# A change to a kernel

A Trainium2 kernel in Tile. Each change is traced through the code before it is run; then its result is given, and at the end why.

## The inputs

From the reference program:

~~~python
D_MODEL = 1024
BATCH = 1
SEQ = 512
DEPTH = 2
HEAD_DIM = 64
HG_HEADS = 4
HG_WIDTH = HG_HEADS * HEAD_DIM
HG_CHUNK = 64
ATT_HEADS = 8
ATT_KV_HEADS = 2
ATT_WIDTH = ATT_HEADS * HEAD_DIM
ATT_KV_WIDTH = ATT_KV_HEADS * HEAD_DIM
WINDOW = 128
ROPE_THETA = 10000.0
SG_GROUPS = 4
SG_WIDTH = SG_GROUPS * HEAD_DIM
SG_CHUNK = 128
MIX_WIDTH = HG_WIDTH + ATT_WIDTH + SG_WIDTH
IN_SPLITS = (HG_WIDTH, HG_WIDTH, HG_WIDTH, HG_WIDTH,
             ATT_WIDTH, ATT_KV_WIDTH, ATT_KV_WIDTH,
             SG_WIDTH, SG_WIDTH)
IN_WIDTH = sum(IN_SPLITS)
D_FF = 2816
PLE_DIM = 256
N_NORMS = 8
EPS = 1e-6
MASK_VALUE = -1e30
LB_FLOOR = 1e-30
kernel_name = "hybrid_hgrn2_swa_sink_sgu_macaron"
_drawn_inputs = setup_inputs
def setup_inputs(seed: int = 0) -> dict:
    key = jax.random.key(seed)
    ks = jax.random.split(key, 20)
    def nrm(k, shape, scale):
        return jax.random.normal(k, shape, jnp.float32) * scale
    x = nrm(ks[0], (BATCH, SEQ, D_MODEL), 1.0)
    p = nrm(ks[1], (DEPTH, BATCH, SEQ, PLE_DIM), 1.0)
    positions = (jnp.arange(SEQ, dtype=jnp.int32)[None, :]
                 + jax.random.randint(ks[2], (BATCH, 1), 0, 1024, dtype=jnp.int32))
    return {
        "x": x,
        "p": p,
        "positions": positions,
        "norm_gains": 1.0 + nrm(ks[3], (DEPTH, N_NORMS, D_MODEL), 0.05),
        "w_in": nrm(ks[4], (DEPTH, D_MODEL, IN_WIDTH), D_MODEL ** -0.5),
        "w_out": nrm(ks[5], (DEPTH, MIX_WIDTH, D_MODEL), MIX_WIDTH ** -0.5),
        "ffn1_gate_up": nrm(ks[6], (DEPTH, D_MODEL, 2 * D_FF), D_MODEL ** -0.5),
        "ffn1_down": nrm(ks[7], (DEPTH, D_FF, D_MODEL), D_FF ** -0.5),
        "ffn2_gate_up": nrm(ks[8], (DEPTH, D_MODEL, 2 * D_FF), D_MODEL ** -0.5),
        "ffn2_down": nrm(ks[9], (DEPTH, D_FF, D_MODEL), D_FF ** -0.5),
        "hgrn_lb_logits": nrm(ks[10], (DEPTH, HG_WIDTH), 0.5),
        "hgrn_norm_gain": 1.0 + nrm(ks[11], (DEPTH, HEAD_DIM), 0.05),
        "attn_sinks": nrm(ks[12], (DEPTH, ATT_HEADS), 0.5),
        "sg_ln_gain": 1.0 + nrm(ks[13], (DEPTH, SG_WIDTH), 0.05),
        "sg_spatial_w": nrm(ks[14], (DEPTH, SG_GROUPS, SG_CHUNK, SG_CHUNK), SG_CHUNK ** -0.5),
        "sg_spatial_b": 1.0 + nrm(ks[15], (DEPTH, SG_GROUPS, SG_CHUNK), 0.1),
        "ple_proj": nrm(ks[16], (DEPTH, PLE_DIM, D_MODEL), PLE_DIM ** -0.5),
        "ple_gate": nrm(ks[17], (DEPTH, D_MODEL, D_MODEL), D_MODEL ** -0.5),
    }
def setup_inputs(seed=0):
    import zlib
    import numpy as np
    out = dict(_drawn_inputs(seed))
    spreads = {}
    factors = {'attn_sinks': 7.766, 'sg_ln_gain': 3.297, 'hgrn_norm_gain': 3.585}
    for name, (base, spread) in spreads.items():
        noise = np.random.default_rng([zlib.crc32(name.encode()), seed]).standard_normal(out[name].shape)
        drawn = base * np.exp(spread * noise) if base else spread * noise
        out[name] = __import__('jax').numpy.asarray(drawn.astype(out[name].dtype))
    for name, factor in factors.items():
        out[name] = (out[name] * factor).astype(out[name].dtype)
    return out
~~~

## The kernel

This version passes the check below. Parts that the changes do not touch are left out, as marked.

~~~python
import math
from contextlib import ExitStack, contextmanager
from functools import partial
import numpy as np
import concourse.bass as bass
import concourse.tile as tile
from concourse import mybir
from concourse._compat import with_exitstack
F32 = mybir.dt.float32
F32R = mybir.dt.float32r
I32 = mybir.dt.int32
U8 = mybir.dt.uint8
BF16 = mybir.dt.bfloat16
AF = mybir.ActivationFunctionType
ALU = mybir.AluOpType
AX = mybir.AxisListType
PSUM = bass.MemoryType.PSUM
P = 128
D = 1024
S = 512
NT = S // P
KD = D // P
DFF = 2816
KF = DFF // P
EPS = 1e-6
NLEV = 7
TINY = 1e-30
CUT = 2.0 ** -60
ALL = slice(None)
def shape_constants():
# ... lines 31 to 37 left out
    for lv in range(NLEV):
# ... lines 39 to 45 left out
        second = tt[(tt // s) % 2 == 1]
        for i, t in enumerate(second):
            base = t // (2 * s) * 2 * s
            lmask[base:base + s, lv, i] = 1
# ... lines 50 to 63 left out
def kernel_body(ctx: ExitStack, tc: tile.TileContext, a: dict, out: bass.AP, phases=None):
    nc = tc.nc
    seq = phases or [(l, f) for l in range(2) for f in ("ffn1", "mix", "ffn2", "ple")]
    const = ctx.enter_context(tc.tile_pool(name="const", bufs=1))
    dpool = ctx.enter_context(tc.tile_pool(name="dpool", bufs=1, space=bass.MemoryType.DRAM))
    hT_pool = ctx.enter_context(tc.tile_pool(name="hT", bufs=5))
    wpool = ctx.enter_context(tc.tile_pool(name="w", bufs=5))
    small = ctx.enter_context(tc.tile_pool(name="small", bufs=8))
    psum = ctx.enter_context(tc.tile_pool(name="psum", bufs=2, space=PSUM))
    bpool = ctx.enter_context(tc.tile_pool(name="boundary", bufs=1))
    upool = ctx.enter_context(tc.tile_pool(name="tiles", bufs=1))
    U_BUFS = {"r": 5, "h": 8}
    PHASE = {"ffn": {"u": (4, 1024), "s": (4, 1024), "x": (4, 1024), "z": (5, 1024)},
# ... lines 77 to 79 left out
    def open_phase(kind):
        cur.update(kind=kind, pool=tc.alloc_tile_pool(name=f"{kind}{len(cur)}", reuse_waits="tile"))
    def close_phase():
        cur["pool"].release()
    def ctile(name, shape, dt=F32, bufs=1):
        return const.tile(shape, dt, tag=name, name=name, bufs=bufs)
    PS_BUFS = {"pg": 2, "pm": 4, "pt": 2}
    def ps(name, tag):
        return psum.tile([P, 512], F32, tag=tag, name=name, bufs=PS_BUFS[tag])
    def ut(name, tag, dt=F32):
        if tag in U_BUFS:
            return upool.tile([P, 512], dt, tag=tag, name=name, bufs=U_BUFS[tag])
        n, w = PHASE[cur["kind"]][tag]
        return cur["pool"].tile([P, w], dt, tag=tag, name=name, bufs=n)
    def bt(name):
        return ut(name, "r")
    def sm(name, w=1, tag="n"):
        return small.tile([P, 8], F32, tag="sm" + tag, name=name)[:, :w]
    def load_const(name, src, shape=None, dt=F32):
        t = ctile(name, shape or list(src.shape), dt)
        nc.sync.dma_start(t[:], src)
        return t
    HN = [slice(0, 512), slice(512, 1024)]
    def tsl(t):
        return slice(t * P, (t + 1) * P)
    ident = load_const("ident", a["c_ident"])
    h = [[ut("h", "h") for _ in range(2)] for _ in range(NT)]
    mhalf = ctile("mhalf", [P, 8])
    nc.vector.memset(mhalf[:], -0.5)
    WST = 2
    newest = {}
    def split_lo(out_, in_, hi, eng=nc.vector):
        newest["lo"] = eng.tensor_tensor(out=out_, in0=in_, in1=hi.bitcast(F32), op=ALU.subtract)
    def cast_hi(out_, in_):
        newest["hi"] = nc.scalar.copy(out_, in_)
    @contextmanager
    def behind(marks):
        with ExitStack() as st:
            for x in marks or ():
                st.enter_context(tc.issue_after(x.ins))
            yield
    def marks():
        return newest["hi"], newest["lo"]
    def w_pair():
        return tuple(wpool.tile([P, 1024], F32R, tag=x, name=x) for x in ("whi", "wlo"))
    def load_w(view, k=None, utag=None, eng=nc.vector):
        st = wpool.tile([P, 1024], F32, tag="wst", name="wst", bufs=WST)
        nc.sync.dma_start(st[:].rearrange("p (a b) -> p a b", a=k) if k else st[:], view)
        if isinstance(utag, list):
            hi, lo = utag
        elif utag and PHASE[cur["kind"]][utag][1] == 1024:
            hi, lo = ut("uwh", utag, F32R), ut("uwl", utag, F32R)
        elif utag:
            his = [ut("uwh", utag, F32R) for _ in range(2)]
            los = [ut("uwl", utag, F32R) for _ in range(2)]
            for n in range(2):
                cast_hi(his[n][:], st[:, n * 512:(n + 1) * 512])
                split_lo(los[n][:], st[:, n * 512:(n + 1) * 512], his[n][:], eng)
            return lambda c, w=512: (his[c // 512][:, c % 512:c % 512 + w], los[c // 512][:, c % 512:c % 512 + w])
        else:
            hi, lo = w_pair()
        cast_hi(hi[:], st[:])
        split_lo(lo[:], st[:], hi[:], eng)
        return lambda c, w=512: (hi[:, c:c + w], lo[:, c:c + w])
    def pow_mhalf(v, w=1, tag="n"):
        r = sm("r", w, tag)
        nc.gpsimd.tensor_tensor(out=r, in0=v, in1=mhalf[:, :w], op=ALU.pow)
        return r
    def load_gain(l, i):
        g = []
        for n in range(2):
            g.append(bpool.tile([P, 512], F32, tag="gain", name=f"gain{l}{i}{n}", bufs=4))
            tc.keep_in_program_order(nc.sync.dma_start(g[n][:], a["norm_gains"][l, i:i + 1, HN[n]].to_broadcast([P, 512])))
        return g
    def post_tile(t, parts, g, scale):
        sums = sm("ssq", 2)
        tmp = [bt("tmp") for _ in range(2)]
        v = sm("v")
        for n in range(2):
            nc.scalar.activation(tmp[n][:], parts[n], AF.Square, scale=1.0 / 32, accum_out=sums[:, n:n + 1])
            if n:
                nc.vector.tensor_scalar(out=v, in0=sums[:, 0:1], scalar1=sums[:, 1:2], scalar2=EPS, op0=ALU.add, op1=ALU.add)
            nc.vector.scalar_tensor_tensor(out=tmp[n][:], in0=parts[n], scalar=scale, in1=g[n][:],
                                           op0=ALU.mult, op1=ALU.mult)
        r = pow_mhalf(v)
        for n in range(2):
            nc.vector.scalar_tensor_tensor(out=h[t][n][:], in0=tmp[n][:], scalar=r, in1=h[t][n][:],
                                     op0=ALU.mult, op1=ALU.add)
    def big(name):
        return hT_pool.tile([P, 4, S], F32R, tag="hT", name=name)
    def new_hT(name, by_tile):
        return by_tile, [big(f"{name}{i}") for i in range(4)]
    def hT_cut(hT, q, t):
        by_tile, x = hT
        if by_tile:
            return x[t][:, q, :].rearrange("p (j s) -> p j s", j=4), x[t][:, 2 + q, :].rearrange("p (j s) -> p j s", j=4)
        return x[q][:, :, tsl(t)], x[2 + q][:, :, tsl(t)]
    def pre_tile(t, g, hT, tag="pt", later=False):
        ss = sm("ss", 2)
        hn = [bt("hn") for _ in range(2)]
        for n in range(2):
            newest["sq"] = nc.scalar.activation(hn[n][:], h[t][n][:], AF.Square, scale=1.0 / 32, accum_out=ss[:, n:n + 1])
        v = sm("v")
        nc.vector.tensor_scalar(out=v, in0=ss[:, 0:1], scalar1=ss[:, 1:2], scalar2=EPS, op0=ALU.add, op1=ALU.add)
        r = pow_mhalf(v)
        for n in range(2):
            newest["hn"] = nc.vector.scalar_tensor_tensor(out=hn[n][:], in0=h[t][n][:], scalar=r, in1=g[n][:], op0=ALU.mult, op1=ALU.mult)
        def turn(tag=tag, pin=lambda x: x):
            for q in range(2):
                pt = ps("ptr", tag)
                for j in range(4):
                    pin(nc.tensor.transpose(pt[:, j * P:(j + 1) * P], hn[q][:, j * P:(j + 1) * P], ident[:]))
                p3 = pt[:].rearrange("p (j s) -> p j s", j=4)
                hi, lo = hT_cut(hT, q, t)
                nc.scalar.copy(hi, p3)
                nc.vector.tensor_tensor(out=lo, in0=p3, in1=hi.bitcast(F32), op=ALU.subtract)
        if later:
            return turn
        turn()
    def split_ps(pt, name, tag):
        hi, lo = tag if isinstance(tag, list) else (ut(name + "h", tag, F32R), ut(name + "l", tag, F32R))
        nc.scalar.copy(hi[:], pt)
        nc.vector.tensor_tensor(out=lo[:], in0=pt, in1=hi[:].bitcast(F32), op=ALU.subtract)
        return hi, lo
    def mm3(acc, lhs, rhs, first, last, pin=lambda x: x):
        (lh, ll), (rh, rl) = lhs, rhs
        pin(nc.tensor.matmul(acc, lh, rh, start=first, stop=False))
        pin(nc.tensor.matmul(acc, lh, rl, start=False, stop=False))
        pin(nc.tensor.matmul(acc, ll, rh, start=False, stop=last))
    def mm1(acc, lhs, rhs, x, first, last):
        nc.tensor.matmul(acc, lhs[x == 2], rhs[x == 1], start=first, stop=last)
    def cut(pair, sl):
        return pair[0][:, sl], pair[1][:, sl]
    def hT_k(hT, k, tok):
        by_tile, x = hT
        if by_tile:
            t, c = tok.start // P, slice(k % 4 * P, (k % 4 + 1) * P)
            return x[t][:, k // 4, c], x[t][:, 2 + k // 4, c]
        return x[k // 4][:, k % 4, tok], x[2 + k // 4][:, k % 4, tok]
    def in_order(ins):
        return tc.keep_in_program_order(ins)
    TAIL, TURN = 4, {4: 0, 6: 1}
    chains, turns = [], {}
    def turn(t, **kw):
        if t in turns:
            turns.pop(t)(**kw)
    FT = [0, 2]
    HALVES = [slice(0, 256), slice(256, 512)]
    def ffn(l, w_gu, w_down, i, ends, hook):
        def w_view(mp, gu, q):
            c0 = gu * DFF + mp * 256
            return w_gu[q * 512:(q + 1) * 512, c0:c0 + 256].rearrange("(k p) c -> p k c", p=P)
        def four(x):
            return x[:].rearrange("p (a b) -> p a b", a=4)
        open_phase("ffn")
        S = {x: [ut(f"S{x}{y}", "s" if x < 3 else "x", F32R) for y in "hl"] for x in (1, 2, 3, 4)}
        raw1 = [ut("wraw", "z") for _ in range(4)]
        first = [(ut("uwh", "u", F32R), ut("uwl", "u", F32R)) for _ in range(2)]
        w = {}
        for gu in range(2):
            for q in range(2):
                st = wpool.tile([P, 1024], F32, tag="wst", name="wst", bufs=WST)
                tc.keep_in_program_order(nc.sync.dma_start(four(st), w_view(0, gu, q)))
                hi, lo = first[q] if gu == 0 else w_pair()
                cast_hi(hi[:], st[:])
                split_lo(lo[:], st[:], hi[:], nc.gpsimd if gu == q == 0 and i == 0 else nc.vector)
                w[gu, q] = hi, lo
                if q and not gu:
                    yield marks()
        yield
        hT = hTs[i]
        turn(0)
        turn(1)
        def whole(half, q, staged=True):
            x = wpool.tile([P, 1024], F32, tag="wst", name="A32", bufs=WST) if staged else ut("A32", "z")
            hi, lo = (hT[1][y][:, :, HALVES[half]].bitcast(F32) for y in (q, 2 + q))
            nc.vector.tensor_tensor(out=four(x), in0=hi, in1=lo, op=ALU.add)
            return x
        def make(n, x, y, op, out):
            nc.vector.tensor_tensor(out=out[:], in0=x[:], in1=y[:], op=op)
            nc.scalar.copy(S[n][0][:], out[:])
        def low(n, x):
            split_lo(S[n][1][:], x[:], S[n][0][:])
        raws = {}
        def load_raw(mp):
            raws[mp] = raw1 if mp == 1 else [ut("wraw", "z" if mp % 2 else "u") for _ in range(4)] if mp < NMP else []
            for j, x in enumerate(raws[mp]):
                pin(nc.sync.dma_start(four(x), w_view(mp, j % 2, j // 2)))
        def split(x):
            hi, lo = w_pair()
            nc.scalar.copy(hi[:], x[:])
            split_lo(lo[:], x[:], hi[:])
            return hi, lo
        def sub(out, x, y):
            nc.vector.tensor_tensor(out=out[:], in0=x[:], in1=y[:], op=ALU.subtract)
        def operands(mp):
            b11, b12, b21, b22 = raws[mp]
            load_raw(mp + 1)
            yield split(b11)
            yield split(b21)
            sub(b11, b12, b11)
            yield split(b11)
            sub(b11, b22, b11)
            sub(b21, b21, b11)
            yield split(b11)
            sub(b12, b22, b12)
            yield split(b22)
            yield split(b12)
            yield split(b21)
        def moving(kind):
            if kind in S:
                hi, lo = S[kind]
                return lambda k: (hi[:, k * 256:(k + 1) * 256], lo[:, k * 256:(k + 1) * 256])
            half, q = kind
            tok = HALVES[half]
            return lambda k: (hT[1][q][:, k, tok], hT[1][2 + q][:, k, tok])
        A11, A12, A22 = (0, 0), (0, 1), (1, 1)
        MS = [("M1", A11), ("M2", A12), ("M5", 1), ("M6", 2), ("M3", 4), ("M7", 3), ("M4", A22)]
        NMP = KF // 2
        gd = [dpool.tile([P, 1024], F32, tag=f"gd{m}", name=f"gd{m}", bufs=2) for m in range(NMP)]
        def pin(ins):
            return tc.keep_in_program_order(ins)
        def product(acc, w, kind, fresh):
            mv = moving(kind)
            for m in range(2):
                for k in range(4):
                    (wh, wl), (ah, al) = w, mv(k)
                    c = slice(k * 256 + m * P, k * 256 + m * P + P)
                    for n, (x, y) in enumerate([(wh, ah), (wh, al), (wl, ah)]):
                        pin(nc.tensor.matmul(acc[:, m * 256:(m + 1) * 256], x[:, c], y, start=fresh and m == k == n == 0,
                                             stop=m == 1 and k == 3 and n == 2, skip_group_check=True))
        def stream():
            for mp in range(2, NMP):
                for (name, kind), w in zip(MS, operands(mp)):
                    yield mp, name, kind, w
        ahead, queue = stream(), []
        def prefetch(n=1):
            for _ in range(n):
                x = next(ahead, None)
                if x:
                    queue.append(x)
        def plain(acc, w, m, gu, tok):
            mms = [(k, x) for x in range(3) for k in range(KD)]
            for k, x in mms:
                hi, lo = w[gu, k // 4]
                c = slice((k % 4) * 256 + m * P, (k % 4) * 256 + m * P + P)
                pin(nc.tensor.matmul(acc[m, gu][:, tok], (hi if x < 2 else lo)[:, c], hT_k(hT, k, tok)[x == 1],
                                     start=(k, x) == mms[0], stop=(k, x) == mms[-1]))
        def store(mp, G):
            pin(nc.sync.dma_start(gd[mp][:], G[:]))
        acc = {(m, gu): ps(f"gu{m}{gu}", ("pg", "pm")[m]) for m in range(2) for gu in range(2)}
        def plain_out(m):
            sg = ut("sg", "r")
            nc.scalar.activation(sg[:], acc[m, 0][:], AF.Silu)
            nc.vector.tensor_tensor(out=sg[:], in0=acc[m, 1][:], in1=sg[:], op=ALU.mult)
            pin(nc.sync.dma_start(gd[0][:, m * 512:(m + 1) * 512], sg[:]))
        LOOK = 4
        st_ = {}
        def m2(x):
            return x[:].rearrange("p (m s) -> p m s", m=2)
        def g_half(G, half):
            return G[:].rearrange("p (m s) -> p m s", m=2)[:, :, HALVES[half]]
        def step(mp, name, kind, w):
            d = st_.setdefault(mp, {})
            if name in ("M1", "M2", "M5"):
                b = {"M1": "X", "M2": "Y", "M5": "Z"}[name]
                d[b] = ps(b, ("pg", "pt")[mp % 2] if b == "X" else "pm")
            bank = {"M2": "Y", "M5": "Z", "M3": "Z"}.get(name, "X")
            product(d[bank][:], w, kind, name in ("M1", "M2", "M5"))
            X, Y, Z = (d.get(x) for x in "XYZ")
            add = nc.vector.tensor_tensor
            if name == "M2":
                d["c11"] = ut("c11", "r")
                nc.scalar.copy(d["c11"][:], X[:])
                add(out=d["c11"][:], in0=Y[:], in1=d["c11"][:], op=ALU.add)
                nc.scalar.activation(d["c11"][:], d["c11"][:], AF.Silu)
            if name == "M5":
                d["c22"] = ut("c22", "r")
                nc.scalar.copy(d["c22"][:], Z[:])
            if name == "M6":
                d["c12"] = ut("c12", "r")
                nc.scalar.copy(d["c12"][:], X[:])
            if name == "M3":
                d["G"] = ut("g", "z") if mp > NMP - 3 else wpool.tile([P, 1024], F32, tag="wst", name="g", bufs=WST)
                add(out=d["c12"][:], in0=Z[:], in1=d["c12"][:], op=ALU.add)
                add(out=g_half(d["G"], 0), in0=m2(d["c12"]), in1=m2(d["c11"]), op=ALU.mult)
            if name == "M7":
                add(out=d["c22"][:], in0=X[:], in1=d["c22"][:], op=ALU.add)
            if name == "M4":
                sg = ut("sg", "r")
                nc.scalar.activation(sg[:], X[:], AF.Silu)
                add(out=g_half(d["G"], 1), in0=m2(sg), in1=m2(d["c22"]), op=ALU.mult)
                store(mp, d["G"])
        def mp1(name, w):
            step(1, name, dict(MS)[name], w)
        load_raw(1)
        b11, b12, b21, b22 = raws[1]
        with tc.manual_schedule(engines={mybir.EngineType.Activation, mybir.EngineType.DVE}):
            w1 = split(b11)
            w2 = split(b21)
            for gu in range(2):
                for m in range(2):
                    plain(acc, w, m, gu, HALVES[0])
                    if 2 * gu + m in FT:
                        turn(2 + FT.index(2 * gu + m), pin=pin)
            a21, a22 = whole(1, 0), whole(1, 1)
            make(1, a21, a22, ALU.add, a22)
            sub(b11, b12, b11)
            low(1, a22)
            w5 = split(b11)
            for gu in range(2):
                plain(acc, w, 0, gu, HALVES[1])
            plain_out(0)
            a11 = whole(0, 0, False)
            make(3, a11, a21, ALU.subtract, a21)
            make(2, a22, a11, ALU.subtract, a11)
            sub(b11, b22, b11)
            low(2, a11)
            for gu in range(2):
                plain(acc, w, 1, gu, HALVES[1])
            plain_out(1)
            load_raw(2)
            w6 = split(b11)
            mp1("M1", w1)
            sub(b21, b21, b11)
            a12 = whole(0, 1)
            make(4, a12, a11, ALU.subtract, a12)
            mp1("M2", w2)
            sub(b12, b22, b12)
            low(4, a12)
            w3 = split(b22)
            mp1("M5", w5)
            low(3, a21)
            w7 = split(b12)
            mp1("M6", w6)
            w4 = split(b21)
        prefetch(1)
        mp1("M3", w3)
        prefetch(1)
        mp1("M7", w7)
        held = (1, "M4", A22, w4)
        while True:
            prefetch(LOOK - len(queue))
            if not queue:
                break
            x = queue.pop(0)
            if x[:2] == (5, "M2"):
                hook(0)
            if x[1] == "M4" and x[0] < NMP - 1:
                held = x
                continue
            if x[1] == "M4":
                step(*held)
            step(*x)
            if x[1] == "M2" and x[0] < NMP - 1:
                step(*held)
        ORD = {0: "pt", 1: "pg", 2: "pm", 3: "pm"}
        accs = {}
        ws, gs = {}, {}
        def down(t, k):
            for n in range(2):
                if not k:
                    accs[t, n] = ps(f"acc{t}{n}", ORD[t])
                mm3(accs[t, n][:], cut(gs[k], tsl(t)), ws[k](n * 512), k == 0, False)
        for k in range(KF):
            if k == 4:
                gpost, npre = ends()
            if k == 6:
                hook(1)
            ws[k] = load_w(w_down[k * P:(k + 1) * P, :])
            if k % 2 == 0:
                gl, gh = ut("gl", "z", F32R), ut("gh", "z", F32R)
                nc.sync.dma_start(gl[:].bitcast(F32), gd[k // 2][:])
                nc.scalar.copy(gh[:], gl[:].bitcast(F32))
                nc.vector.tensor_tensor(out=gl[:], in0=gl[:].bitcast(F32), in1=gh[:].bitcast(F32), op=ALU.subtract)
            gs[k] = tuple(x[:, (k % 2) * 512:(k % 2 + 1) * 512] for x in (gh, gl))
            if k < KF - TAIL:
                for t in range(NT):
                    down(t, k)
        def parts(t):
            return [accs[t, n][:] for n in range(2)]
        for t in range(NT):
            tail = [(n, k) for n in range(2) for k in range(KF - TAIL, KF)]
            if t == NT - 1:
                early(i + 1)
                for e in range(2):
                    post_tile(e, parts(e), gpost, 0.5)
                    turns[e] = npre(e, later=True)
                tail.sort(key=lambda x: x[1])
            for u, (n, k) in enumerate(tail):
                mm3(accs[t, n][:], cut(gs[k], tsl(t)), ws[k](n * 512), False, k == KF - 1, pin)
                if t == NT - 1 and u in TURN and (u == 4 or seq[i + 1][1] == "mix"):
                    with behind(() if TURN[u] else (newest["sq"], newest["hn"])):
                        turn(TURN[u], tag=("pg", "pt")[TURN[u]], pin=pin)
        for t in (2, 3):
            chains.append((t, parts(t), gpost, 0.5, npre))
        close_phase()
    def mix_w(l, j):
        return a["w_in"][l][j * 256:(j + 1) * 256, 1792:].rearrange("(k p) c -> p k c", p=P), 2
    def ple_w(l, k):
        return a["ple_gate"][l, k * P:(k + 1) * P, :], None
    got = {}
    def early(i):
        l, f = seq[i]
        view = mix_w if f == "mix" else ple_w
        got[i] = []
        if f == "mix":
            x = big("w0")
            got[i].append(load_w(*view(l, 0), [x[:, y:y + 2, :].rearrange("p a b -> p (a b)") for y in (0, 2)]))
        got[i].append(load_w(*view(l, len(got[i]))))
    def ple(l, i, ends):
        open_phase("ple")
# ... lines 492 to 494 left out
        for j in range(2):
            nc.sync.dma_start(raw[j][:].rearrange("p (t c) -> p t c", t=2),
                              a["p"][l, 0, j * 256:(j + 1) * 256, :].rearrange("(t p) c -> p t c", p=P))
        wg = got[i]
        for k in range(1, KD):
            wg.append(load_w(*ple_w(l, k), (held["b"], held["c"][:2], held["c"][2:])[k - 1] if k < 4 else None))
            if k == 4:
                wp = [load_w(a["ple_proj"][l, x * P:(x + 1) * P, :], utag="a") for x in range(2)]
# ... lines 503 to 507 left out
        PT = [8, 2]
        pT = []
        def turn_p():
            for k in range(2):
                pt = ps("ppT", "pt")
                for t in range(NT):
                    nc.tensor.transpose(pt[:, tsl(t)], raw[t // 2][:, (t % 2) * 256 + k * P:(t % 2) * 256 + (k + 1) * P], ident[:])
                pT.append(split_ps(pt[:], "pT", held["q"][2 * k:2 * k + 2]))
        def embed(t, pj):
            for n in range(2):
                for k in range(2):
                    mm3(pj[n][:], cut(pT[k], tsl(t)), wp[k](n * 512), k == 0, k == 1)
        for t in range(NT):
            pj = [ps("pj", "pm") for n in range(2)]
            gt = [ps("gate", "pg") for n in range(2)]
            if t == NT - 1 and nturns[0]:
                nturns[0]()
            if t:
# ... lines 526 to 532 left out
            turn(t)
            for u, (n, k) in enumerate(steps):
                mm3(gt[n][:], hT_k(hT, k, tsl(t)), wg[k](n * 512), k == ks[0], k == ks[-1])
                if u == PT[0]:
                    turn(t + 1)
                    if not t:
                        turn_p()
                if t == NT - 1 and u == PT[1] and nturns[1]:
                    nturns[1]()
            if not t:
                embed(t, pj)
            if t < NT - 1:
                ys = []
                for n in range(2):
                    y = ut("y", "t") if t else ys0[n]
                    nc.scalar.activation(y[:], gt[n][:], AF.Sigmoid)
                    nc.vector.tensor_tensor(out=y[:], in0=pj[n][:], in1=y[:], op=ALU.mult)
                    ys.append(y[:])
                post_tile(t, ys, gpost, 1.0)
                nturns[t] = npre(t, later=True)
                if t == NT - 2 and nturns[t]:
                    turns[t] = nturns[t]
        def last():
            for n in range(2):
                y = bt("y")
                nc.scalar.activation(y[:], gt[n][:], AF.Sigmoid)
                nc.vector.tensor_tensor(out=pj[n][:], in0=pj[n][:], in1=y[:], op=ALU.mult)
            return [x[:] for x in pj]
        chains.append((NT - 1, last, gpost, 1.0, npre))
        close_phase()
    mixers = any(f == "mix" for _, f in seq)
    C = {}
    def mix_setup():
# ... lines 566 to 568 left out
        lm = ut("lmst", "r")
        nc.sync.dma_start(lm[:, :NLEV * 64], a["c_lmask"])
        nc.vector.tensor_copy(C["lmask"][:], lm[:, :NLEV * 64])
        C["spans"] = ctile("spans", [P, 8 * P], F32R)
        for i in range(2):
            st = ut("spst", "r")
            nc.sync.dma_start(st[:], a["c_spans"][:, i * 512:(i + 1) * 512])
            nc.vector.tensor_copy(C["spans"][:, i * 512:(i + 1) * 512], st[:])
        lb = ctile("lb", [P, 8, 4])
        lg = ctile("lg", [P, 4])
        nc.sync.dma_start(lg[:].rearrange("p (l c) -> p l c", l=2), a["hgrn_lb_logits"].rearrange("l (c p) -> p l c", p=P))
        mx, e, sm_, pr = ctile("lbm", [P, 2]), ctile("lbe", [P, 4]), ctile("lbs", [P, 2]), ctile("lbp", [P, 4])
        nc.vector.tensor_tensor(out=mx[:], in0=lg[:, 0:2], in1=lg[:, 2:4], op=ALU.max)
        for l in range(2):
            nc.vector.tensor_tensor(out=e[:, 2 * l:2 * l + 2], in0=lg[:, 2 * l:2 * l + 2], in1=mx[:], op=ALU.subtract)
        pl = nc.scalar.preload_act_table_set("natural_log_exp_and_others")
        with tc.issue_after(tc.keep_in_program_order(pl).ins):
            nc.scalar.activation(e[:], e[:], AF.Exp)
            nc.vector.tensor_tensor(out=sm_[:], in0=e[:, 0:2], in1=e[:, 2:4], op=ALU.add)
            nc.vector.reciprocal(sm_[:], sm_[:])
            for l in range(2):
                nc.vector.tensor_tensor(out=pr[:, 2 * l:2 * l + 2], in0=e[:, 2 * l:2 * l + 2], in1=sm_[:], op=ALU.mult)
            LB, A_, CC, CA, KD_, OM, T0, T1 = (lb[:, i, :] for i in range(8))
            nc.vector.tensor_tensor(out=LB[:, 0:2], in0=pr[:, 0:2], in1=pr[:, 0:2], op=ALU.subtract)
            nc.vector.tensor_tensor(out=LB[:, 2:4], in0=pr[:, 0:2], in1=pr[:, 2:4], op=ALU.add)
            nc.vector.tensor_tensor(out=LB[:, 2:4], in0=LB[:, 2:4], in1=pr[:, 0:2], op=ALU.subtract)
            nc.vector.tensor_scalar(out=T0, in0=LB, scalar1=TINY, scalar2=None, op0=ALU.max)
            nc.vector.tensor_tensor(out=KD_, in0=T0, in1=LB, op=ALU.subtract)
            nc.vector.tensor_scalar(out=T1, in0=T0, scalar1=1.0 / CUT, scalar2=1.0, op0=ALU.mult, op1=ALU.min)
            nc.vector.tensor_scalar(out=T0, in0=T0, scalar1=CUT, scalar2=None, op0=ALU.max)
            nc.scalar.activation(T0, T0, AF.Ln)
            nc.scalar.activation(T1, T1, AF.Ln)
            nc.vector.tensor_tensor(out=A_, in0=T0, in1=T1, op=ALU.add)
            nc.vector.tensor_scalar(out=OM, in0=LB, scalar1=-1.0, scalar2=1.0, op0=ALU.mult, op1=ALU.add)
            nc.vector.tensor_scalar(out=CC, in0=OM, scalar1=CUT, scalar2=None, op0=ALU.max)
            nc.scalar.activation(CC, CC, AF.Ln)
            nc.vector.tensor_tensor(out=CA, in0=CC, in1=A_, op=ALU.subtract)
        C["lb"] = dict(A=A_, c=CC, cA=CA, kd=KD_, om=OM)
        pi = ut("pi", "r", I32)
        nc.sync.dma_start(pi[:], a["positions"].to_broadcast([P, S]))
        ang = ut("ang", "r")
        nc.vector.tensor_copy(ang[:], pi[:])
# ... lines 611 to 617 left out
        MAGIC = 1.5 * 2 ** 23
        for nm, turn, off in (("sin", 0.0, 0.0), ("cos", 0.25, math.pi / 2)):
            tb = ctile(nm, [P, S])
            n_ = ut("nturn", "r")
            nc.vector.tensor_scalar(out=n_[:], in0=ang[:], scalar1=float(np.float32(1 / (2 * math.pi))), scalar2=turn, op0=ALU.mult, op1=ALU.add)
            nc.vector.tensor_scalar(out=n_[:], in0=n_[:], scalar1=MAGIC, scalar2=None, op0=ALU.add)
            nc.vector.tensor_scalar(out=n_[:], in0=n_[:], scalar1=MAGIC, scalar2=None, op0=ALU.subtract)
            src = ang
            for cst in (C1, C2, C3, C4):
                nc.vector.scalar_tensor_tensor(out=tb[:], in0=n_[:], scalar=-cst, in1=src[:], op0=ALU.mult, op1=ALU.add)
                src = tb
            if off:
                nc.vector.tensor_scalar(out=tb[:], in0=tb[:], scalar1=float(np.float32(off)), scalar2=None, op0=ALU.add)
            nc.vector.tensor_scalar(out=tb[:], in0=tb[:], scalar1=3.1415925, scalar2=-3.1415925, op0=ALU.min, op1=ALU.max)
            C[nm] = tb
        for nm in ("sin", "cos"):
# ... lines 634 to 638 left out
    def mix_params(l):
        d = {}
        d["sink"] = ctile("sink", [P, 8], bufs=2)
        nc.sync.dma_start(d["sink"][:], a["attn_sinks"][l:l + 1, :].to_broadcast([P, 8]))
        d["hgain"] = ctile("hgain", [P, 64], bufs=2)
        nc.sync.dma_start(d["hgain"][:], a["hgrn_norm_gain"][l:l + 1, :].to_broadcast([P, 64]))
        d["lng"] = ctile("lng", [P, 256])
        nc.sync.dma_start(d["lng"][:], a["sg_ln_gain"][l:l + 1, :].to_broadcast([P, 256]))
        d["sgb"] = ctile("sgb", [P, 4], bufs=2)
        nc.sync.dma_start(d["sgb"][:], a["sg_spatial_b"][l].rearrange("g t -> t g"))
        raw = ut("sgw", "r")
        nc.sync.dma_start(raw[:].rearrange("p (g s) -> p g s", g=4), a["sg_spatial_w"][l].rearrange("g t s -> t g s"))
        triu = ut("triu", "r")
        nc.sync.dma_start(triu[:, :P], a["c_triu"])
        pt = ps("wT", "pt")
        for g in range(4):
            nc.tensor.transpose(pt[:, tsl(g)], raw[:, tsl(g)], ident[:])
        d["wT"] = ctile("wT", [P, 512])
        nc.vector.tensor_tensor(out=d["wT"][:].rearrange("p (g s) -> p g s", g=4), in0=pt[:].rearrange("p (g s) -> p g s", g=4),
                                in1=triu[:, :P].unsqueeze(1).to_broadcast([P, 4, P]), op=ALU.mult)
        return d
    def mix(l, i, ends, prms):
        yield from mix_body(l, i, ends, prms)
    def mix_body(l, i_, ends, prms):
        W = a["w_in"][l]
        tt, stt, ts_ = nc.vector.tensor_tensor, nc.vector.scalar_tensor_tensor, nc.vector.tensor_scalar
        act = nc.scalar.activation
        def rows_cols(c0, in_l=0):
            return [load_w(W[j * 256:(j + 1) * 256, c0:c0 + 512].rearrange("(k p) c -> p k c", p=P), 2,
                           "e" if j < in_l else None) for j in range(4)]
        def cols(c0):
            return [load_w(W[q * 512:(q + 1) * 512, c0:c0 + 256].rearrange("(k p) c -> p k c", p=P), 4) for q in range(2)]
        def tok_gemm(w, t, name):
            acc = ps(name, "pg")
            turn(t)
            for k in range(KD):
                if k == 3:
                    turn(t + 1)
                mm3(acc[:], hT_k(hT, k, tsl(t)), w[k // 2]((k % 2) * 512), k == 0, k == KD - 1)
            return acc
        def chan_gemm(w, m, name):
            acc = ps(name, "pg")
            for k in range(KD):
                mm3(acc[:], w[k // 4]((k % 4) * 256 + m * P, P), hT_k(hT, k, ALL), k == 0, k == KD - 1)
            return acc
# ... lines 684 to 704 left out
        def lact(*args, **kw):
            with tc.issue_after(pl.ins):
                act(*args, **kw)
# ... lines 708 to 744 left out
        def gates(i):
            g, e = gt[i], ut("ge", "t")
            lact(e[:], g[:], AF.Abs)
            lact(e[:], e[:], AF.Exp, scale=-1.0)
            lact(e[:], e[:], AF.Ln, bias=1.0)
            stt(out=e[:], in0=g[:], scalar=0.0, in1=e[:], op0=ALU.min, op1=ALU.subtract)
            lact(e[:], e[:], AF.Exp)
            nc.gpsimd.tensor_tensor(out=g[:].rearrange("p (a d) -> p a d", d=64), in0=e[:].rearrange("p (a d) -> p a d", d=64),
                                    in1=prm["hgain"][:].unsqueeze(1).to_broadcast([P, 8, 64]), op=ALU.mult)
        def vtok(n):
            return vt[n // 2][:, (n % 2) * 256:(n % 2) * 256 + 256]
        oT = [dict() for _ in range(NT)]
        def sgu(n):
            pm = ps("sgm", "pt")
            for g in range(4):
                pin(nc.tensor.matmul(pm[:, g * 64:(g + 1) * 64], prm["wT"][:, tsl(g)], ug[n][:, 256 + g * 64:256 + (g + 1) * 64], start=True, stop=True))
            for g in range(4):
                gs = slice(g * 64, (g + 1) * 64)
                stt(out=ug[n][:, gs], in0=pm[:, gs], scalar=prm["sgb"][:, g:g + 1], in1=ug[n][:, gs], op0=ALU.add, op1=ALU.mult)
        def sg_out(i):
            pt = ps("sgT", "pt")
            for j in range(4):
                pin(nc.tensor.transpose(pt[:, tsl(j)], ug[2 * i + j // 2][:, tsl(j % 2)], ident[:]))
            o = split_ps(pt[:], "osg", "l")
            for j in range(4):
                oT[2 * i + j // 2][6 + j % 2] = cut(o, tsl(j))
        ogs = {}
        KENG = [nc.vector, nc.gpsimd]
        def hgrn(n, c, sh):
            TG = "th"
            E = []
# ... lines 776 to 794 left out
            K, Q = [], []
# ... lines 796 to 855 left out
        def hg_norm(i):
            og, sq = ogs[i], ut("sq", "t")
            o3, q3 = og[:].rearrange("p (a d) -> p a d", d=64), sq[:].rearrange("p (a d) -> p a d", d=64)
            act(sq[:], og[:], AF.Square)
            s8 = sm("s8", 8, "h")
            nc.vector.tensor_reduce(out=s8, in_=q3, axis=AX.X, op=ALU.add)
            ts_(out=s8, in0=s8, scalar1=1.0 / 64, scalar2=EPS, op0=ALU.mult, op1=ALU.add)
            r = pow_mhalf(s8, 8, "h")
            tt(out=og[:], in0=og[:], in1=gt[i][:], op=ALU.mult)
            tt(out=o3, in0=o3, in1=r.unsqueeze(2).to_broadcast([P, 8, 64]), op=ALU.mult)
        ohg = []
        def hg_out(i):
            pt = ps("hgT", "pt")
            for j in range(4):
                nc.tensor.transpose(pt[:, tsl(j)], ogs[i][:, tsl(j)], ident[:])
            if not i:
                ohg.append(big("ohg"))
            o = ohg[0][:, 2 * i, :], ohg[0][:, 2 * i + 1, :]
            nc.scalar.copy(o[0], pt[:])
            nc.vector.tensor_tensor(out=o[1], in0=pt[:], in1=o[0].bitcast(F32), op=ALU.subtract)
            for j in range(4):
                oT[2 * i + j // 2][j % 2] = cut(o, tsl(j))
        def sgu_pair(i):
            sgu(2 * i)
            sgu(2 * i + 1)
            sg_out(i)
        R0, R1 = slice(0, 64), slice(64, 128)
        kd, va, qr = [ut("kd", "p") for _ in range(2)], [], []
        def swap_halves(raw):
            sw = ut("sw", "r")
            for b in range(4):
                nc.sync.dma_start(sw[b * 32:b * 32 + 32, :], raw[(b ^ 1) * 32:(b ^ 1) * 32 + 32, :])
            return sw
        def rope(raw, sw, outs):
            t1 = ut("t1", "r")
            nc.gpsimd.tensor_tensor(out=t1[:], in0=raw[:], in1=C["cos"][:], op=ALU.mult)
            tt(out=raw[:], in0=sw[:], in1=C["sin"][:], op=ALU.mult)
            for rows, dst in outs:
                tt(out=dst[rows, :], in0=raw[rows, :], in1=t1[rows, :], op=ALU.add)
        def keys(raw, sw):
            rope(raw, sw, [(R0, kd[0]), (R1, kd[1])])
            nc.scalar.copy(kd[0][R1, :], kd[0][R0, :])
            nc.scalar.copy(kd[1][R0, :], kd[1][R1, :])
        def values_tok(raw, sw):
            pt = ps("avp", "pm")
            for n in range(NT):
                pin(nc.tensor.transpose(pt[:, tsl(n)], raw[:, tsl(n)], ident[:]))
            va.append(ut("va", "l"))
            nc.scalar.copy(va[0][:], pt[:])
        def query(raw, sw):
            q = ut("qr", "p")
            rope(raw, sw, [(ALL, q)])
            qr.append(q)
        fin = []
        LK = 7
# ... lines 911 to 920 left out
            def half_cols(c0):
                return [load_w(W[:, c0:c0 + P].rearrange("(k p) c -> p k c", p=P), KD)]
# ... lines 923 to 940 left out
        def pin(ins):
            return tc.keep_in_program_order(ins)
        def attention(n):
# ... lines 944 to 973 left out
            PT = {}
# ... lines 975 to 996 left out
        X = [3, 3, 2, 8, 4, 2]
        def go(k):
            for _ in range(k):
                next(fill, None)
# ... lines 1001 to 1037 left out
        for _ in fill:
# ... lines 1039 to 1042 left out
        def out_gemm(t, keep):
            acc = [ps("wo", ("pg", "pt")[t % 2]) for n in range(2)]
            keep.append([x[:] for x in acc])
            first = 5 if t == NT - 1 else 4
            for n, k in [(n, k) for k in ks[:first] for n in range(2)] + [(n, k) for n in range(2) for k in ks[first:]]:
                mm3(acc[n][:], oT[t][k], wo[k](n * 512), k == ks[0], k == ks[-1], pin)
                yield
        def load_h(t):
            h[t] = [ut("h", "h") for _ in range(2)]
            for n in range(2):
                nc.sync.dma_start(h[t][n][:], aways[i_][t][n][:])
        for t in range(NT):
            load_h(t)
        U = [5, 1, 11, 13, 4, 2]
# ... lines 1057 to 1082 left out
    PRE = {"ffn1": 0, "mix": 2, "ffn2": 4, "ple": 6}
    hTs, aways = {}, {}
    def make_pre(i):
        if i >= len(seq):
            def fin(t, later=False):
                for n in range(2):
                    nc.sync.dma_start(out[0, tsl(t), HN[n]], h[t][n][:])
# ... lines 1090 to 1095 left out
        away = [[dpool.tile([P, 512], F32, tag=f"away{t}{n}", name=f"away{t}{n}") for n in range(2)] for t in range(NT)]
        aways[i] = away
        def pre(t, tag="pt", later=False):
            todo_ = pre_tile(t, g, hTs[i], tag, later)
            for n in range(2):
                nc.scalar.dma_start(away[t][n][:], h[t][n][:])
            return todo_
        return pre
    def maker(i):
        def ends():
            l, f = seq[i]
            return load_gain(l, PRE[f] + 1), make_pre(i + 1)
        return ends
    prms = {}
    state = {"setup": not mixers}
    def hook_for(i):
        def hook(part):
            if i + 1 < len(seq) and seq[i + 1][1] == "mix":
                if part and not state["setup"]:
                    mix_setup()
                    state["setup"] = True
                if not part:
                    prms[i + 1] = mix_params(seq[i + 1][0])
        return hook
    def phase(i):
        l, f = seq[i]
        if f == "mix":
            return mix(l, i, maker(i), prms)
        if f == "ple":
            return ple(l, i, maker(i))
        return ffn(l, a[f + "_gate_up"][l], a[f + "_down"][l], i, maker(i), hook_for(i))
    def drain(gen):
        for _ in gen:
            pass
# ... lines 1130 to 1132 left out
    def load_x(t):
        for n in range(2):
            nc.sync.dma_start(h[t][n][:], a["x"][0, tsl(t), HN[n]])
# ... lines 1136 to 1149 left out
        todo = list(chains)
# ... lines 1151 to 1162 left out
_INS = ["x", "p", "positions", "norm_gains", "w_in", "w_out", "ffn1_gate_up", "ffn1_down", "ffn2_gate_up", "ffn2_down",
        "hgrn_lb_logits", "hgrn_norm_gain", "attn_sinks", "sg_ln_gain", "sg_spatial_w", "sg_spatial_b", "ple_proj", "ple_gate"]
def kernel(**inputs):
# ... lines 1166 to 1171 left out
    for name, arr in named.items():
        arrays[f"in_{name}_dram"] = arr
        aps[name] = nc.dram_tensor(f"in_{name}_dram", arr.shape, mybir.dt.from_np(arr.dtype), kind="ExternalInput").ap()
    o = nc.dram_tensor("out_0_dram", (1, S, D), F32, kind="ExternalOutput").ap()
# ... lines 1176 to 1180 left out
~~~

## The check

Each version is built for the chip and then run in the instruction-level simulator with its race detector on. The run must end, and the outputs must be finite and agree with the reference within bounds. A version can fail by a data race, a semaphore race, a deadlock, NaN or inf, wrong values, a read of memory that it has not written, or a refusal by the build. The simulator fills memory that was never written with NaN and refuses most reads of bytes that still belong to an earlier tile. Tile gives a tile its slot at its first write; tiles of one tag take their slots in the order in which the code first writes them, while other ready work may be reordered; a deadlock over slots is found when the kernel is built. The race detector takes semaphore waits and drains, with what follows from them, as order. Queue order serves between TensorE's matmuls and transposes, except in the row-tile case below; on another engine it does not order a compute instruction's write after an earlier compute instruction's read, whatever the distance. It also counts as data races, when nothing orders them, two engines on one PSUM bank and 32-partition quadrant, reads included; two matmuls from different row tiles of one tiling mode into one bank and quadrant; and two Pool instructions in which different Q7 cores both read or both write the same 16 partitions, the cores being counted from each operand's start partition. A wait on an engine's compute instruction covers its earlier compute instructions. Most reads of SBUF or PSUM bytes last written under another tensor's name are refused, padding included.

## Change 1, to the kernel above

~~~diff
--- before.py
+++ after.py
@@ -224,6 +224,7 @@
         if t in turns:
             turns.pop(t)(**kw)
     FT = [0, 2]
+    FAST = [4, 5, 6, 7, 8]
     HALVES = [slice(0, 256), slice(256, 512)]
     def ffn(l, w_gu, w_down, i, ends, hook):
         def w_view(mp, gu, q):
@@ -297,6 +298,7 @@
         MS = [("M1", A11), ("M2", A12), ("M5", 1), ("M6", 2), ("M3", 4), ("M7", 3), ("M4", A22)]
         NMP = KF // 2
         gd = [dpool.tile([P, 1024], F32, tag=f"gd{m}", name=f"gd{m}", bufs=2) for m in range(NMP)]
+        gsum = {m: dpool.tile([P, 1024], F32, tag=f"gs{m}", name=f"gs{m}", bufs=2) for m in FAST}
         def pin(ins):
             return tc.keep_in_program_order(ins)
         def product(acc, w, kind, fresh):
@@ -327,6 +329,13 @@
                                      start=(k, x) == mms[0], stop=(k, x) == mms[-1]))
         def store(mp, G):
             pin(nc.sync.dma_start(gd[mp][:], G[:]))
+        def sums(mp, G):
+            x = wpool.tile([P, 1024], F32, tag="wst", name="gsum", bufs=WST)
+            s2, s3, s1, s4 = (x[:, j * 256:(j + 1) * 256] for j in range(4))
+            a11, a21, a12, a22 = (G[:, j * 256:(j + 1) * 256] for j in range(4))
+            for o, y, z, op in ((s1, a21, a22, ALU.add), (s2, s1, a11, ALU.subtract), (s3, a11, a21, ALU.subtract), (s4, a12, s2, ALU.subtract)):
+                nc.vector.tensor_tensor(out=o, in0=y, in1=z, op=op)
+            pin(nc.sync.dma_start(gsum[mp][:], x[:]))
         acc = {(m, gu): ps(f"gu{m}{gu}", ("pg", "pm")[m]) for m in range(2) for gu in range(2)}
         def plain_out(m):
             sg = ut("sg", "r")
@@ -370,6 +379,8 @@
                 nc.scalar.activation(sg[:], X[:], AF.Silu)
                 add(out=g_half(d["G"], 1), in0=m2(sg), in1=m2(d["c22"]), op=ALU.mult)
                 store(mp, d["G"])
+                if mp in FAST:
+                    sums(mp, d["G"])
         def mp1(name, w):
             step(1, name, dict(MS)[name], w)
         load_raw(1)
@@ -418,6 +429,36 @@
         prefetch(1)
         mp1("M7", w7)
         held = (1, "M4", A22, w4)
+        ready, kept = [], {}
+        def halves(x):
+            return x[:, :512], x[:, 512:]
+        def prepare(j):
+            mp = FAST[j]
+            if not j:
+                kept["T"] = [ut("T", "u") for _ in range(2)]
+                kept["O"] = [ut("O", "u") for _ in range(2)] + [ut("O", "s") for _ in range(2)]
+                kept["Q"] = [ut("Q", "s") for _ in range(2)]
+            if j == 1:
+                kept["U"] = [ut("U", "x") for _ in range(2)]
+                kept["O"] += [ut("O", "x")]
+                kept["Q"] += [ut("Q", "x")]
+            e = wpool.tile([P, 1024], F32, tag="wst", name="wst", bufs=WST)
+            o, t, q = kept["O"][j], kept["T"][j % 2], halves(kept["Q"][j // 2])[j % 2]
+            pin(nc.sync.dma_start(e[:], w_down[2 * mp * P:(2 * mp + 1) * P, :]))
+            pin(nc.sync.dma_start(o[:], w_down[(2 * mp + 1) * P:(2 * mp + 2) * P, :]))
+            ga = split_g([(slice(0, 256), gd[mp][:, :256]), (slice(256, 1024), gsum[mp][:, :768])])
+            (b11, b12), (b21, b22), (t1, t2) = halves(e), halves(o), halves(t)
+            for x, y, z in ((t1, b12, b11), (t2, b22, t1), (b12, b22, b12), (q, b21, t2)):
+                nc.vector.tensor_tensor(out=x, in0=y, in1=z, op=ALU.subtract)
+            ready.append((ga, split(t), split(e)))
+        def split_g(cuts):
+            gl, gh = ut("gl", "z", F32R), ut("gh", "z", F32R)
+            for c, src in cuts:
+                pin(nc.sync.dma_start(gl[:, c].bitcast(F32), src))
+            w_ = slice(0, cuts[-1][0].stop)
+            nc.scalar.copy(gh[:, w_], gl[:, w_].bitcast(F32))
+            nc.vector.tensor_tensor(out=gl[:, w_], in0=gl[:, w_].bitcast(F32), in1=gh[:, w_].bitcast(F32), op=ALU.subtract)
+            return gh, gl
         while True:
             prefetch(LOOK - len(queue))
             if not queue:
@@ -425,41 +466,76 @@
             x = queue.pop(0)
             if x[:2] == (5, "M2"):
                 hook(0)
+            if x[:2] == (NMP - 1, "M7"):
+                prepare(0)
             if x[1] == "M4" and x[0] < NMP - 1:
                 held = x
                 continue
             if x[1] == "M4":
                 step(*held)
+                prepare(1)
             step(*x)
             if x[1] == "M2" and x[0] < NMP - 1:
                 step(*held)
         ORD = {0: "pt", 1: "pg", 2: "pm", 3: "pm"}
-        accs = {}
+        accs = {(t, n): ps(f"acc{t}{n}", ORD[t]) for t in (2, 3, 0, 1) for n in range(2)}
+        C11, C12, C21, C22 = ([accs[t, n] for t in ts] for ts in ((0, 1), (2, 3)) for n in range(2))
+        def three(acc, lhs, rhs, first, last):
+            (lh, ll), (rh, rl) = lhs, rhs
+            for x, (u, v) in enumerate(((lh, rh), (lh, rl), (ll, rh))):
+                pin(nc.tensor.matmul(acc, u, v, start=first and not x, stop=last and x == 2, skip_group_check=True))
+        def quarter(c, ga, ja, w, jw, start, stop=False):
+            for e in range(2):
+                three(c[e][:], cut(ga, slice(ja * 256 + e * P, ja * 256 + e * P + P)), cut(w, slice(jw * 512, jw * 512 + 512)), start, stop)
+        for j in range(len(FAST)):
+            if j == len(ready):
+                prepare(j)
+            ga, wt, we = ready[j]
+            m1 = (C11, ga, 0, we, 0, not j)
+            todo = [(C22, ga, 1, wt, 1, not j), (C21, ga, 2, we, 1, not j)]
+            todo = [m1] + todo if j == len(FAST) - 1 else todo + [m1]
+            for x in todo + [(C12, ga, 3, wt, 0, not j)]:
+                quarter(*x, j == len(FAST) - 1)
+        U, CC = ([x[:, :512], x[:, 512:]] for x in kept["U"])
+        for e in range(2):
+            nc.scalar.copy(U[e], C11[e][:])
+            nc.vector.tensor_tensor(out=U[e], in0=C22[e][:], in1=U[e], op=ALU.add)
+        for e in range(2):
+            nc.vector.tensor_tensor(out=CC[e], in0=C21[e][:], in1=U[e], op=ALU.add)
+        for e in range(2):
+            nc.vector.tensor_tensor(out=CC[e], in0=C12[e][:], in1=CC[e], op=ALU.add)
+        wq = {}
+        for j, mp in enumerate(FAST):
+            gb = split_g([(slice(0, 512), gd[mp][:, 512:]), (slice(512, 768), gsum[mp][:, 768:])])
+            wo_ = split(kept["O"][j])
+            if j % 2 == 0:
+                wq = split(kept["Q"][j // 2])
+            quarter(C11, gb, 0, wo_, 0, False)
+            quarter(C21, gb, 1, wq, j % 2, False)
+            quarter(C12, gb, 2, wo_, 1, False)
         ws, gs = {}, {}
+        KS = [2 * mp + x for mp in range(NMP) if mp not in FAST for x in range(2)]
         def down(t, k):
             for n in range(2):
-                if not k:
-                    accs[t, n] = ps(f"acc{t}{n}", ORD[t])
-                mm3(accs[t, n][:], cut(gs[k], tsl(t)), ws[k](n * 512), k == 0, False)
-        for k in range(KF):
-            if k == 4:
+                three(accs[t, n][:], cut(gs[k], tsl(t)), ws[k](n * 512), k == KS[0] and t > 1 and n == 1, False)
+        for u, k in enumerate(KS):
+            if u == 0:
                 gpost, npre = ends()
-            if k == 6:
+            if u == 1:
                 hook(1)
             ws[k] = load_w(w_down[k * P:(k + 1) * P, :])
             if k % 2 == 0:
-                gl, gh = ut("gl", "z", F32R), ut("gh", "z", F32R)
-                nc.sync.dma_start(gl[:].bitcast(F32), gd[k // 2][:])
-                nc.scalar.copy(gh[:], gl[:].bitcast(F32))
-                nc.vector.tensor_tensor(out=gl[:], in0=gl[:].bitcast(F32), in1=gh[:].bitcast(F32), op=ALU.subtract)
+                gh, gl = split_g([(slice(0, 1024), gd[k // 2][:])])
             gs[k] = tuple(x[:, (k % 2) * 512:(k % 2 + 1) * 512] for x in (gh, gl))
-            if k < KF - TAIL:
+            if u < len(KS) - TAIL:
                 for t in range(NT):
                     down(t, k)
         def parts(t):
+            for n in range(t < 2, 2):
+                nc.vector.tensor_tensor(out=accs[t, n][:], in0=accs[t, n][:], in1=(U, CC)[t > 1 and n][t % 2], op=ALU.add)
             return [accs[t, n][:] for n in range(2)]
         for t in range(NT):
-            tail = [(n, k) for n in range(2) for k in range(KF - TAIL, KF)]
+            tail = [(n, k) for n in range(2) for k in KS[-TAIL:]]
             if t == NT - 1:
                 early(i + 1)
                 for e in range(2):
@@ -467,7 +543,7 @@
                     turns[e] = npre(e, later=True)
                 tail.sort(key=lambda x: x[1])
             for u, (n, k) in enumerate(tail):
-                mm3(accs[t, n][:], cut(gs[k], tsl(t)), ws[k](n * 512), False, k == KF - 1, pin)
+                three(accs[t, n][:], cut(gs[k], tsl(t)), ws[k](n * 512), False, k == KS[-1])
                 if t == NT - 1 and u in TURN and (u == 4 or seq[i + 1][1] == "mix"):
                     with behind(() if TURN[u] else (newest["sq"], newest["hn"])):
                         turn(TURN[u], tag=("pg", "pt")[TURN[u]], pin=pin)
~~~

### Trace

1. Hunks in order.
- `FAST = [4..8]`; `gsum` adds five DRAM tiles.
- `sums`: one more `wst` tile, four DVE ops, a store; called after `store` at M4.
- `prepare`, `split_g`: T, O, Q, U from tags u, s, x; e from `wst`; gl, gh from z; two `split` pairs from whi/wlo.
- `prepare(0)` at (10, M7), `prepare(1)` at (10, M4), since NMP = 22 // 2 = 11.
- `accs` made up front; `three`, `quarter`; a first FAST loop, U/CC sums, a second FAST loop.
- KS = 0..7, 18..21, of which `down` runs over 0..7; `parts` adds into PSUM; the tail uses `three`.

2. Algebra. G is (m, s), so its quarters are m0-half0, m0-half1, m1-half0, m1-half1 = a11, a21, a12, a22. gsum holds [s2, s3, s1, s4]; ga = [a11, s2, s3, s1]; gb = [a12, a22, s4]. t = [T1 = b12-b11, T2 = b22-T1]; e becomes [b11, T3 = b22-b12]; q = b21-T2.
- First loop: C11 = P1, C22 = s2·T2 = P6, C21 = s3·T3 = P7, C12 = s1·T1 = P5.
- U = P1+P6; CC = P7+U+P5.
- Final C11 = P1 + a12·b21. C12 = P5 + s4·b22 + U. C21 = P7 + a22·q + U. C22 restarts at k = 0 (`t > 1 and n == 1`) and gets CC.
- `range(t < 2, 2)` adds U for n = 1 when t < 2; for t > 1, U for n = 0 and CC for n = 1. This is Winograd's form, and the comprehension gives C12 = accs[0..1, 1], C21 = accs[2..3, 0]. The values agree.

3. PSUM bits. `start` is `not j` for both e, each on its own [P, 512] bank. After the reads for U and CC, later matmuls without start add onto set bits; the Trainium skill, PSUM page, states a synchronised read in mid-group is allowed and that ScalarE/VectorE leave the bits alone. Each DVE op has one PSUM input, and the `parts` write is fp32. Nothing fails here.

4. Tag z (5 slots) near the end. raws[mp] is z for odd mp, u for even: raws[9] takes four z slots. `d["G"]` is z for mp > 8. Main-loop order: (10,M1), (10,M2) without the held step, since `x[0] < NMP - 1` is false, so (9,M4) stays held until (10,M4). G9 is first written at (9,M3) and lives until `store(9)`; G10 is written at (10,M3) and lives until `store(10)`. raws[9] is fully split by then. So before `prepare(0)` two slots are held.
- `prepare(0)` at (10,M7): gl, gh, making four slots. They live until the j = 0 quarters, which are pinned after all (10,·) products.
- `step(*held)` finishes G9 and stores it; that slot frees. Live: G10, gl0, gh0.
- `prepare(1)`: gl1, gh1, making five. It fits.
- `prepare(2)` needs two: G10 frees after its store, gl0/gh0 after j = 0. No cycle on z.

5. Tags whi/wlo (`wpool` bufs = 5 each). Which pairs are live? At the pop of (10,M7) the queue holds only (10,M4). Pairs: w(9,M4), w(10,M7), w(10,M4). `prepare(0)` adds wt0 and we0: five. The step (10,M7) frees one and `step(*held)` frees another. `prepare(1)` takes those two: w(10,M4), wt0, we0, wt1, we1. The two freed pairs are read by matmuls pinned ahead of everything that needs wt1, so this closes.

6. Tags u, s, x (4 slots each). At `prepare(0)` the u slots hold raws[10], whose last readers are the splits for M4, M7, M3, already traced. Does slot reuse wait on later work? b22 is read by split(b22) (5th yield), b12 6th, b21 7th, all waiting for w slots freed by earlier products. T0 and O0 get slots from these. T1 and O1 follow in `prepare(1)`: u has exactly T0, T1, O0, O1.
- s holds S1, S2 hi/lo. `kept["Q"][0]` is tag s and is written in `prepare(0)`. S1 is read by M5, S2 by M6; both (10,M5) and (10,M6) precede (10,M7). Q0, then O2, Q1, O3: four s tiles. Fine.
- x holds S3, S4. S4 is last read at (10,M3), S3 at (10,M7). Q2, O4, U0, U1: four tiles. `kept["O"]` has five entries, `kept["Q"]` three; j = 4 uses Q[2], first half.

7. Who writes Q[2]? `halves(kept["Q"][j // 2])[j % 2]`: j = 0, 1 fill Q0; j = 2, 3 fill Q1; j = 4 writes only `Q[2][:, :512]`. Five is odd, so no j = 5 exists. In the second loop at j = 4, `j % 2 == 0` gives `wq = split(kept["Q"][2])`. `split` runs `nc.scalar.copy(hi[:], x[:])` and `split_lo(lo[:], x[:], hi[:])` over all 1024 columns. Columns 512..1023 of Q[2] were never written under that name. The slot is an x slot, last held by an S3 or S4 tile written over all 1024 columns by `make` or `low`. So the copy reads bytes last written under another tensor's name. The matmul uses only `j % 2 = 0`, the written half, so values would be right, but the check refuses the read itself. This happens in the first ffn, on every schedule.

8. Other partial tiles. `split_g` for gb writes 0..767 and `w_` stops at 768; `quarter` cuts ja ≤ 2, ending at 768. Covered. T is written in both halves before `split(t)`. U tiles: both halves written before reads. gsum: s1..s4 cover all 1024 columns.

9. Tag `wst` (2 slots). G for mp ≤ 8 is `wst`. At held (4,M4), run after (5,M2): G4 live, `gsum` takes the second slot; G5 is first written at (5,M3), after both free. Held (8,M4) runs after (9,M2), G9 being z. In `prepare`, e frees after `split(e)`. No cycle.

10. PSUM slots. pm has 4: Y10 lives until its add at M2; Z9 is read at M3, so it frees; Z10 frees at (10,M3). X9 is "pt" (mp odd), X10 "pg". accs take 2 pt, 2 pg, 4 pm, all eight banks, as before. At j = 0 the order is C22, C21 (pm), C11 (pt, pg), C12; they wait on the Silu reads of X9 and X10, which depend only on earlier pinned matmuls. The tail `turn` takes pg/pt after `post_tile` frees accs 1 and 0.

11. Pinned DMA order. In `prepare(0)` the O0 load is pinned before `store(9)`; it waits for a u slot freed by a split needing a w slot freed by products up to (10,M6), none of which need that store. The second loop's `split_g` waits on z slots freed by j = 3, 4 quarters. `hook(1)` calls `mix_setup`, partly left out; it is not judged. Tag r is untouched by U and CC.

12. Weighing. Slot counts on z, whi/wlo, u, s and x are exactly full but no cycle was found; a build refusal over pinned order stays possible and would come first. The certain fault is step 7: `split(kept["Q"][2])` reads the half that no `prepare` writes, still holding an S tile's bytes. The forecast is a refused read of another tile's data.

Verdict before the run: it reads memory that it has not written, or goes out of bounds (chance of passing: 6 in 100).

### Result

The version read memory that it had not written, or went out of bounds.

~~~text
RuntimeError: Attempt to read data for sbuf tensor Q_2807 (id: 327) accessed memory that's potentially conflicting with
  - S4h_161 (line 93, id: 38)
~~~

## Trying a fix

Step 7 found it: Q_2807 is `kept["Q"][2]`, and S4h_161 is the x-slot tile whose bytes remain in columns 512 to 1023. The repair must limit the last `split` to the 512 columns that `prepare(4)` writes. Step 8 cleared the other partial tiles.

~~~diff
--- before.py
+++ after.py
@@ -267,8 +267,8 @@
             for j, x in enumerate(raws[mp]):
                 pin(nc.sync.dma_start(four(x), w_view(mp, j % 2, j // 2)))
-        def split(x):
+        def split(x, n=1024):
             hi, lo = w_pair()
-            nc.scalar.copy(hi[:], x[:])
-            split_lo(lo[:], x[:], hi[:])
+            nc.scalar.copy(hi[:, :n], x[:, :n])
+            split_lo(lo[:, :n], x[:, :n], hi[:, :n])
             return hi, lo
         def sub(out, x, y):
@@ -510,5 +510,5 @@
             wo_ = split(kept["O"][j])
             if j % 2 == 0:
-                wq = split(kept["Q"][j // 2])
+                wq = split(kept["Q"][j // 2], 512 * min(2, len(FAST) - j))
             quarter(C11, gb, 0, wo_, 0, False)
             quarter(C21, gb, 1, wq, j % 2, False)
~~~

The widths become 1024, 1024 and 512 for j = 0, 2 and 4, and the last `quarter` on `wq` reads only columns 0 to 511. No tile, slot or instruction is added, so the build that already succeeded should hold. What remains is a fault hidden behind the stopped run: a race in the restarted banks of C22 or the adds in `parts`, or wrong values. The recounted algebra agrees, which makes a pass likely. Chance of passing: 80 in 100.

The patched version passed the check.

The run confirms that the algebra of step 2 agrees with the reference and that nothing else in the change fails the check; the patched version was not run on a chip. The patch cures the fault: the stale half is no longer read, and `quarter` at j = 4 uses the 512 columns still split. It adds no wait and gives up no part of the change.

## Why change 1 failed

The rule comes from the check: most reads of bytes last written under another tensor's name are refused, the copy in `split` among them, whether or not a result depends on them. Before the change, each tile that `split` received had been loaded whole by `load_raw`, so its fixed width was safe.

By the code only the checker objects: `quarter(C21, gb, 1, wq, j % 2, False)` takes columns 0..511 at j = 4, so the stale half of hi and lo reaches no matmul (not run on a chip).

The trace in hindsight. Step 7 decided it, with the right cause. Steps 7 and 8 hold. Step 6 leaves out b11 of raws[10], whose last reader is the split for M6, which does not change its conclusion. The message narrows "an S3 or S4 tile" to S4h. Since it is the simulator that refuses such a read, the doubt of step 12 is settled: the build accepted the pinned order and the full slot counts. By the code the refused split is the eighth w pair of the second FAST loop and has to wait for pairs that earlier quarters of that loop free, so the first FAST loop had run without deadlock. The patched version then ran to its outputs, which bears out the algebra of step 2 and the PSUM reading of step 3. Step 11 left `mix_setup` unjudged and rested nothing on it.

To carry over. Where a change packs two per-trip results into halves of one tile by `j // 2` and `j % 2`, check whether the trip count is odd. Then check whether a whole-tile helper such as `split` reads the half that the last trip never writes.
